# A change to a kernel

A Trainium2 kernel in raw Bass. Each change is traced through the code before it is run; then its result is given, and at the end why.

## The inputs

From the reference program:

~~~python
D_MODEL = 1024
BATCH = 1
SEQ = 512
DEPTH = 1
HEAD_DIM = 64
ATTN_HEADS = 8
ATTN_W = ATTN_HEADS * HEAD_DIM
CONV_W = 256
MEM_HEADS = 4
MEM_W = MEM_HEADS * HEAD_DIM
MIX_W = ATTN_W + CONV_W + MEM_W
N_MEM = 256
DILATED_PATTERNS = ((128, 1), (512, 4), (2048, 16))
ROPE_THETA = 500000.0
ROT_DIM = HEAD_DIM // 4
CONV_K = 31
FFN_CONV_K = 3
D_FF = 2816
IN_COLS = 3 * ATTN_W + 2 * CONV_W + MEM_W
SPLITS = (ATTN_W, 2 * ATTN_W, 3 * ATTN_W, 3 * ATTN_W + 2 * CONV_W)
NORM_EPS = 1e-6
NEG_INF = -1e30
DEPTH_2 = 2
FOX_HEADS = 8
NSA_HEADS = 8
NSA_KV_HEADS = 2
NSA_GROUP = NSA_HEADS // NSA_KV_HEADS
CMP_BLOCK = 32
CMP_STRIDE = 16
CMP_HIDDEN = 4 * HEAD_DIM
SEL_BLOCK = 64
SEL_TOPK = 16
WINDOW = 512
Q_BLOCK = 128
ROPE_DIM = HEAD_DIM // 4
D_FF_2 = 4 * D_MODEL
RMS_EPS = 1e-6
FORGET_BIAS_INIT = 3.0
FORCE_SCORE = 1e6
NEG_BIG = -1e30
FOX_W = FOX_HEADS * HEAD_DIM
NSA_W = NSA_HEADS * HEAD_DIM
KV_W = NSA_KV_HEADS * HEAD_DIM
D_IN = sum(SPLITS_2)
def setup_inputs(seed=0):
    out = dict(first_inputs(seed))
    for name, value in second_inputs(seed + 1).items():
        if name != "x":
            out[name + "_2"] = value
    return out
def setup_inputs(seed=0):
    import zlib
    import numpy as np
    out = dict(_drawn_inputs(seed))
    spreads = {}
    factors = {'mix_norm_g': 6.98,
     'mem_norm_g': 8.0,
     'q_norm_g': 8.0,
     'k_norm_g': 8.0,
     'mq_norm_g': 8.0,
     'mk_norm_g': 8.0,
     'conv_dw_b': 4.167,
     'conv_ln_g': 6.126,
     'conv_ln_b': 7.287,
     'ffn_norm_g': 3.717,
     'ffn_dw_b': 3.722,
     'norm_mix_2': 7.44,
     'b_forget_2': 5.378,
     'cmp_pos_2': 8.0,
     'cmp_b1_2': 8.0,
     'cmp_b2_2': 8.0,
     'norm_mlp_2': 3.831,
     'norm_final_2': 2.867}
    for name, (base, spread) in spreads.items():
        noise = np.random.default_rng([zlib.crc32(name.encode()), seed]).standard_normal(out[name].shape)
        drawn = base * np.exp(spread * noise) if base else spread * noise
        out[name] = __import__('jax').numpy.asarray(drawn.astype(out[name].dtype))
    for name, factor in factors.items():
        out[name] = (out[name] * factor).astype(out[name].dtype)
    return out
~~~

## The kernel

This version passes the check below. Parts that the changes do not touch are left out, as marked.

~~~python
import numpy as np
import concourse.bass as bass
from concourse import mybir
from contextlib import ExitStack
P = 128
S = 512
D = 1024
DC = D // P
HD = 64
NMEM = 256
CONV_K, CONV_W = 31, 256
HALO = CONV_K // 2
FF1, FF2 = 2816, 4096
LAYERS = 2
CMP_LEN, CMP_STEP = 32, 16
NCMP = (S - CMP_LEN) // CMP_STEP + 1
EPS = 1e-6
BIG = 1e30
TT = S // P
# ... lines 20 to 45 left out
def build(nc, xT, memT, positions, wstream, params, fconst, bconst, lncount, trig2, out):
# ... lines 47 to 50 left out
    with ctx:
        KIB = 1024
        base = 16512
        def at(name, shape, dtype, offset):
            return nc.alloc_sbuf_tensor_at(name, [P, *shape], dtype, offset=base + offset)
# ... lines 56 to 63 left out
        R = 84 * KIB
# ... lines 65 to 67 left out
        v1 = at("v1", [TT, 512], f32, R + 24 * KIB)
        qm = at("qm", [2, S], f32, R + 32 * KIB)
        km = at("km", [2, NMEM], f32, R + 36 * KIB)
        vm = at("vm", [2, 256], f32, R + 40 * KIB)
        conv_in = at("conv_in", [2, S + 2 * HALO], f32, R + 42 * KIB)
        lnr = at("lnr", [TT], f32, R + 59 * KIB)
        lni = at("lni", [TT], f32, R + 59 * KIB + 64)
        wake = at("wake", [S], bf16, R + 86 * KIB)
        sqc = at("sqc", [2, S], f32, R + 83 * KIB)
        lny = at("lny", [2, S], f32, R + 83 * KIB)
        sqm = at("sqm", [2, NMEM], f32, R + 83 * KIB)
        accm = at("accm", [NMEM], f32, R + 85 * KIB)
        conv_acc = at("conv_acc", [2, S], f32, R + 47 * KIB)
# ... lines 81 to 92 left out
        mix_hi = at("mix_hi", [DC, S], f32r, R)
        mix_lo = at("mix_lo", [DC, S], f32r, R + 16 * KIB)
# ... lines 95 to 121 left out
        ya_hi = at("ya_hi", [4, S], f32r, R + 68 * KIB)
        ya_lo = at("ya_lo", [4, S], f32r, R + 76 * KIB)
        yn_hi = at("yn_hi", [4, S], f32r, R + 52 * KIB)
        yn_lo = at("yn_lo", [4, S], f32r, R + 60 * KIB)
        mt = at("mt", [2, S], f32, R + 84 * KIB)
        hid_hi = at("hid_hi", [16, S], f32r, R)
        hid_lo = at("hid_lo", [16, S], f32r, R + 32 * KIB)
        sq = at("sq", [2, S], f32, T)
        rt = at("rt", [S], f32, T + 4 * KIB)
        ri = at("ri", [S], f32, T + 6 * KIB)
        tmp = at("tmp", [3, S], f32, T + 8 * KIB)
        t1 = at("t1", [S], f32, T + 14 * KIB)
        acc = t1
        mid_b = at("mid_b", [S], bf16, T + 6 * KIB)
# ... lines 136 to 141 stand in the diff
        par = at("par", [NPAR], f32, Q)
        Q += (NPAR * 4 + 31) // 32 * 32
        fc = at("fc", [5 * P + S + 96], f32, Q)
        Q += (5 * P + S + 96) * 4
        bc = at("bc", [5 * P + 4 * 248 + 8 * P], bf16, Q)
        Q += (5 * P + 4 * 248 + 8 * P) * 2
        neg_g = at("neg_g", [2], f32, Q)
        zero = at("zero", [1], f32, Q + 32 + 1024 + 512)
        cols = at("cols", [4, 64], f32, Q + 32)
        cmpc = at("cmpc", [4, TT, 8], f32, Q + 32 + 1024)
# ... lines 152 to 154 left out
        ident, rot, headmean, mean1024, mean256 = (fc[:, i * P:(i + 1) * P] for i in range(5))
# ... lines 156 to 161 left out
        def pcol(name, i=0, n=1):
            a = PAR[name][0] + i
            return par[:, a:a + n]
        ps = [ctx.enter_context(nc.psum_tensor(f"bank{i}", [P, S], f32)) for i in range(8)]
# ... lines 166 to 178 left out
        qk_sq, qk_sum, qk_var, qk_rt, qk_ri, qk_wide, qk_row, qk_raw, qk_final, rope_sum = (
            sem(n) for n in ("qk_sq", "qk_sum", "qk_var", "qk_rt", "qk_ri", "qk_wide", "qk_row", "qk_raw", "qk_final",
# ... lines 181 to 185 left out
        scored, row_min, row_exp, row_sum, p_scaled, p_turned, p_kept, pv_done = (
            sem(n) for n in ("scored", "row_min", "row_exp", "row_sum", "p_scaled", "p_turned", "p_kept",
                             "pv_done"))
        conv_taps, ln_sum, ln_centred, ln_sq, ln_rt, ln_full, ln_hi, ln_lo = (
            sem(n) for n in ("conv_taps", "ln_sum", "ln_centred", "ln_sq", "ln_rt", "ln_full", "ln_hi", "ln_lo"))
        ln_ri, ln_row = sem("ln_ri"), sem("ln_row")
        o_hi, o_lo = sem("o_hi"), sem("o_lo")
# ... lines 193 to 207 left out
        def tile(kind, i, block, n, bank=None):
# ... lines 209 to 213 left out
        for n, (kind, i) in enumerate(IN1_ORDER):
            IN1.append(tile(kind, i, B_IN1 + n, 1, n if n < 4 else (n - 4) % 3))
        QK = {t: e for e, t in enumerate(t for t in IN1 if tiles[t][0] in ("q", "k", "qm", "km"))}
# ... lines 217 to 220 left out
        OUT1 = [tile("add", m, B_OUT1 + m, 1) for m in range(DC)]
# ... lines 222 to 263 left out
        U1 = ([("b1", 2 * p + r, t) for p in range(4) for t in range(TT) for r in range(2)]
              + [("mem", 2 * p + r, t) for p in range(2) for t in range(TT) for r in range(2)])
        UF = [("fox", 2 * p + r, t) for p in range(4) for both in ((0, 3), (1, 2)) for t in both for r in range(2)]
        UN = [(k, p + 4 * r, t) for p in range(4) for both in ((0, 3), (1, 2)) for k in ("sel", "win")
              for t in both for r in range(2)]
        units, FIRST = list(U1), {"b1": 0}
        for l in range(LAYERS):
            FIRST["fox", l] = len(units)
            units += [u + (l,) for u in UF]
            FIRST["nsa", l] = len(units)
            units += [u + (l,) for u in UN]
        NU = len(units)
        def width(u):
            kind, _, t = units[u][:3]
            return S if kind == "b1" else NMEM if kind == "mem" else P * (t + 1)
        LIN_OF = {FIRST["fox", l]: l for l in range(LAYERS)}
        GATED = ("sel", "win")
        def col_of(u):
            return (u + 16) % 64
        def s_bank(u):
            first = (2, 7, 0, 1) if units[u][3:] == (0,) else (0, 1, 2, 7)
            return ps[first[u % 4]]
        def in_place(u):
# ... lines 287 to 309 stand in the diff
        @block.sync
        def _(sp):
            sp.dma_start(w_raw[:, 0, :], wstream[0]).then_inc(w_loaded[0], 16)
            for n in range(4):
                sp.dma_start(x[:, 2 * n:2 * n + 2, :], xT[:, 2 * n:2 * n + 2, :]).then_inc(x_loaded[n], 16)
            for s in range(1, RING):
                sp.dma_start(w_raw[:, s, :], wstream[s]).then_inc(w_loaded[s], 16)
            sp.dma_start(mem_x[:, :, :], memT).then_inc(mem_loaded, 16)
# ... lines 318 to 346 left out
        def _(pool):
# ... lines 348 to 369 left out
            for n, (b0, b1) in enumerate(RUNS):
                split_run(b0, b1)
                if b1 < NBLOCKS:
                    with pool.Fori(0, 4) as turn:
                        for j in range(6):
                            slot, loads = (b1 + j) % RING, turn * 2 + ((b1 + j) // RING + 1)
                            if j in (0, 3):
                                pool.wait_ge(w_loaded[slot], loads * 16)
                                pool.wait_ge(w_split, turn * 6 + (b1 + j))
# ... lines 379 to 383 left out
        def _(pe):
            last_on_bank = {}
            def linear(t, hi, lo, cols_, chunks, ready=None, first_chunk=0, last=True, base=0, part=None):
                kind, i, block_, n, bank, _, _ = tiles[t]
                c0, c1 = part or (0, chunks)
                if c0 == 0:
                    if bank in last_on_bank:
                        pe.wait_ge(*took(last_on_bank[bank]))
                    last_on_bank[bank] = t
                for c in range(c0, c1):
                    b_, j = block_ + (c + base) // 8, (c + base) % 8
                    if j == 0 or c == 0:
                        pe.wait_ge(w_split, b_ + 1)
                    if ready is not None:
                        pe.wait_ge(ready[0], ready[1] + c + 1)
                    wh, wl = w_hi[:, b_ % RING, j * P:(j + 1) * P], w_lo[:, b_ % RING, j * P:(j + 1) * P]
                    a_h, a_l = hi[:, first_chunk + c, 0:cols_], lo[:, first_chunk + c, 0:cols_]
                    nc.tensor.matmul(ps[bank][:, 0:cols_], wh, a_h, start=c == 0, stop=False)
                    nc.tensor.matmul(ps[bank][:, 0:cols_], wh, a_l, start=False, stop=False)
                    mm = nc.tensor.matmul(ps[bank][:, 0:cols_], wl, a_h, start=False, stop=c == chunks - 1)
                    if last and (j == 7 or c == chunks - 1):
                        mm.then_inc(blocks_done, 1)
            def linear_w1(t, half):
                _, n, block_, _, bank, _, _ = tiles[t]
                kv, b_, q = n // 2, block_ + 3 * half, 2 * (n % 2) + half
                pe.wait_ge(w_split, b_ + 1)
                for c in range(4 * q, 4 * q + 4):
                    rows, j = slice(64 * (c % 2), 64 * (c % 2) + 64), c % 4
                    mm = nc.tensor.matmul(ps[bank][rows, kv * 256:(kv + 1) * 256], cmp_g[:, kv, c, :],
                                          w_raw[:, b_ % RING, j * 256:(j + 1) * 256], start=c < 2, stop=c >= 14)
                mm.then_inc(blocks_done, 1)
            def fold_w1(l, kv):
                pe.wait_ge(w1_kept, 2 * l + kv + 1)
                for f in range(2):
                    a_ = P + (2 * kv + f) * 2 * NCMP
                    mm = nc.tensor.matmul(ps[4][:, a_:a_ + 2 * NCMP], w1sum[:, f * P:(f + 1) * P], fold,
                                          start=True, stop=True)
                mm.then_inc(w1_folded, 1)
            def norm_rows(n):
                pe.wait_ge(norm_acc, adds_before(n + 1))
                if n == 2:
                    pe.wait_ge(qk_final, len(QK))
# ... lines 426 to 428 left out
            def norm_mean_half(n, part, cols_=S):
# ... lines 430 to 438 left out
                src = (sq if n != 1 else sqm)[:, last, :] if part else (acc if n != 1 else accm)[:, :]
                for t in range(cols_ // P):
                    mm = nc.tensor.matmul(ps[7][:, t:t + 1], src[:, t * P:(t + 1) * P], mean1024[:, 0:1],
                                          start=part == t == 0, stop=part == 1 and t == cols_ // P - 1)
                return mm
            def norm_mean(n, cols_=S):
                norm_mean_half(n, 0, cols_)
                norm_mean_half(n, 1, cols_).then_inc(norm_sum, 1)
# ... lines 447 to 449 left out
            def norm_spread(n, cols_=S):
                pe.wait_ge(norm_ri, 2 if n else 1)
                for t in range(cols_ // P):
                    col = ri[:, t:t + 1]
                    mm = nc.tensor.matmul(ps[7][:, t * P:(t + 1) * P], bass.AP(col.tensor, col.offset, [col.ap[0], [0, P]]),
                                          ident, start=True, stop=True)
                mm.then_inc(norm_row, 1)
# ... lines 457 to 462 left out
            def turn_tile(src, bank, n, rows=P):
                for t in range(n):
                    mm = nc.tensor.transpose(ps[bank][:, t * rows:(t + 1) * rows], src[0:rows, t * P:(t + 1) * P],
                                             ident[0:rows, 0:rows])
                return mm
            def rotate(n, src, cols_=S):
# ... lines 469 to 472 left out
                nc.tensor.matmul(ps[5][:, 0:cols_], rot, src, start=True, stop=True).then_inc(rotated, 1)
            def scores(i, u0, freed, n=2):
                kind = units[i][0]
                for u in range(i, i + n):
                    _, h, t = units[u][:3]
                    w = width(u)
                    if u - u0 < 4:
                        pe.wait_ge(*freed[u - u0])
                    elif in_place(u - 4):
                        pe.wait_ge(p_scaled, u - 3)
                    else:
                        pe.wait_ge(row_min if units[u - 4][0] == "b1" else row_exp, u - 3)
                    if kind == "fox":
                        nc.tensor.matmul(s_bank(u)[:, 0:w], headsel[0:96, h, :], c3[0:96, 0:w], start=True, stop=False)
                for u in range(i, i + n):
                    _, h, t = units[u][:3]
                    w = width(u)
                    r = slice(HD * (u % 2), HD * (u % 2) + HD)
                    if kind == "b1":
                        q_, k_ = q1[r, h // 2, t * P:(t + 1) * P], k1[r, h // 2, :]
                    elif kind == "mem":
                        q_, k_ = qm[r, h // 2, t * P:(t + 1) * P], km[r, h // 2, :]
                    elif kind == "fox":
                        q_, k_ = qa[r, h // 2, t * P:(t + 1) * P], ka[r, h // 2, 0:w]
                    else:
                        q_ = qb[r, h % 4, t * P:(t + 1) * P]
                        k_ = ksw[r, 0 if kind == "sel" else 1, 0:w]
                    mm = nc.tensor.matmul(s_bank(u)[:, 0:w], q_, k_, start=kind != "fox", stop=True)
                    mm.then_inc(scored, 1)
            def turn(j, u0):
                for u in (j, j + 1):
                    pe.wait_ge(p_scaled, u + 1)
                    if u - 2 >= u0:
                        pe.wait_ge(p_kept, u - 1)
                    for c in range(width(u) // P):
# ... lines 508 to 529 stand in the diff
                t2 = units[j + 2][2]
                pe.wait_ge(p_kept, j + 4)
                if kind != "win":
                    pe.wait_ge(o_lo, outputs_before(j))
                held, keys = turned(j), (va if kind == "fox" else vsw[:, 0 if kind == "sel" else 1, :, :])
                for c in range(t2 + 1):
                    for r in range(2):
                        first = h * HD if kind == "fox" else 0
                        v_ = keys[:, c, first + r * HD:first + (r + 1) * HD]
                        rows = slice(HD * r, HD * r + HD)
                        if c <= t:
                            nc.tensor.matmul(ps[6][rows, 0:2 * P], v_, held[:, r:4:2, c * P:(c + 1) * P],
                                             start=c == 0 and kind != "win", stop=False)
                        else:
                            mm = nc.tensor.matmul(ps[6][rows, P:2 * P], v_, held[:, 2 + r, c * P:(c + 1) * P],
                                                  start=False, stop=kind == "fox" and c == t2)
                if kind == "win":
                    for r in range(2):
                        mm = nc.tensor.matmul(ps[6][HD * r:HD * r + HD, 0:2 * P], vbd[:, r, (h % 4) * HD:(h % 4 + 1) * HD],
                                              cprobT[:, t:t2 + 1:t2 - t, r * P:(r + 1) * P], start=False, stop=True)
# ... lines 550 to 566 stand in the diff
                    if g == 0:
                        turn(j, u0)
                        scores(j + 2, u0, freed)
                    elif g == 1:
                        scores(j, u0, freed)
                        scores(j + 2, u0, freed)
                        turn(j - 2, u0)
                    else:
                        turn(j - 4, u0)
                        scores(j, u0, freed, 4)
                        turn(j - 2, u0)
# ... lines 578 to 583 left out
                turn(un - 4, u0)
# ... lines 585 to 588 left out
                pe.wait_ge(c_kept, TT * (LIN_OF[u0] + 1))
                linear(gate_tiles[0], hn_hi, hn_lo, S, DC)
                group_values(un - 4)
                for g in range(1, 17):
# ... lines 593 to 599 left out
                    if g < 16:
                        linear(gate_tiles[g], hn_hi, hn_lo, S, DC)
                        group_values(j)
                    else:
                        pe.wait_ge(o_lo, outputs_before(un))
                        linear(mix[0], ya_hi, ya_lo, S, 4, last=False)
                        group_values(j)
                        linear(mix[1], ya_hi, ya_lo, S, 4, last=False)
            def conv_mean():
                pe.wait_ge(conv_taps, 2 * CONV_K)
                for c in range(2):
                    mm = nc.tensor.matmul(ps[3][:, :], mean256, conv_acc[:, c, :], start=c == 0, stop=c == 1)
                mm.then_inc(ln_sum, 1)
            def conv_variance():
                pe.wait_ge(ln_sq, 2)
                for t in range(TT):
                    for c in range(2):
# ... lines 617 to 631 stand in the diff
                    pe.wait_ge(*took(last_on_bank[3]))
                else:
                    pe.wait_ge(c_kept, done)
                nc.tensor.matmul(ps[3][:, 0:8 * NCMP], identb, cmask[:, t, :], start=True, stop=False)
                for pair in range(4):
                    both = ps[3][:, 0:8 * NCMP].rearrange("p (g s n) -> p g s n", g=2, s=4)[:, :, pair, :]
                    mm = nc.tensor.matmul(both, qb[:, pair, t * P:(t + 1) * P], kc[:, :, :], start=False, stop=pair == 3)
                mm.then_inc(c_scored, 1)
            def compressed_turn(u0, t):
                pe.wait_ge(c_prob, TT * LIN_OF[u0] + t + 1)
                for g in range(2):
                    mm = nc.tensor.transpose(ps[3][:, g * P:(g + 1) * P],
                                             cprob[:, 4 * g:4 * g + 4, :].rearrange("p a b -> p (a b)"), ident)
                mm.then_inc(c_turned, 1)
            pe.wait_ge(wake_set, 1)
            for _ in range(WAKE):
                nc.tensor.matmul(ps[3][:, :], wake[:, 0:P], wake[:, :], start=True, stop=True)
            first_free = [took(IN1[19]), took(IN1[20]), took(IN1[21]), (qk_final, len(QK))]
            for i in range(len(IN1) + 2):
                if i < len(IN1):
# ... lines 652 to 660 left out
                    elif i == len(IN1) - 1:
# ... lines 662 to 664 left out
                        pe.wait_ge(qk_final, QK[IN1[15]] + 1)
# ... lines 666 to 678 left out
                if 0 <= i - 1 < len(IN1):
                    t = IN1[i - 1]
                    w = tokens(t)
                    if t in QK:
                        pe.wait_ge(qk_sq, QK[t] + 1)
                        if QK[t]:
                            pe.wait_ge(qk_ri, QK[t])
                        for c in range(w // P):
                            mm = nc.tensor.matmul(ps[4][:, 2 * c:2 * c + 2], sq[:, QK[t] % 2, c * P:(c + 1) * P],
                                                  headmean[:, 0:P:HD], start=True, stop=True)
                        mm.then_inc(qk_sum, 1)
                    if t in ROPE:
                        pe.wait_ge(qk_raw, QK[t] + 1)
# ... lines 692 to 698 left out
                        turn_tile(vt1[:, TURNED[t] % 2, :], 6, w // P).then_inc(v_turned, 1)
                if 0 <= i - 2 < len(IN1) and IN1[i - 2] in QK:
                    t = IN1[i - 2]
                    e = QK[t]
                    pe.wait_ge(qk_wide, e + 1)
                    if e:
                        pe.wait_ge(qk_final, e)
                    else:
# ... lines 707 to 716 stand in the diff
                linear(t, mix_hi, mix_lo, S, DC)
            linear_pair(UP1[0], UP1[1], (norm_lo, 2 * DC), 2)
            for t in UP1[2:]:
                linear(t, hn_hi, hn_lo, S, DC)
            for n, t in enumerate(DN1):
                linear(t, hid1_hi, hid1_lo, S, 22, (ff_lo, 0) if n == 0 else None)
            roped_n, v_done = len(ROPE), len(TURNED)
            for l in range(LAYERS):
# ... lines 725 to 729 left out
                def finish(m):
# ... lines 731 to 737 left out
                    if kind == "v":
                        pe.wait_ge(*took(t))
                        pe.wait_ge(v_kept, v_done)
                        turn_tile(sq[:, v_done % 2, :], 6, TT).then_inc(v_turned, 1)
                        v_done += 1
                for i in range(len(jobs) + 2):
# ... lines 744 to 776 left out
                    if i == 2:
                        pe.wait_ge(*took(jobs[0]))
                        turn_tile(fgs[:, :], 4, TT, 32).then_inc(fg_turned, 1)
                    if i == 7:
                        pe.wait_ge(fg_log, l + 1)
                        for t in range(TT):
                            mm = nc.tensor.matmul(ps[4][0:8, t * P:S], lf[:, t, :], tri[:, 0:S - t * P],
                                                  start=t == 0, stop=t == TT - 1)
                        mm.then_inc(fg_cum, 1)
                    if i == 15:
                        pe.wait_ge(*took(ph["cmp"][1]))
                        for g in range(2):
                            for f in range(2):
                                mm = nc.tensor.matmul(ps[4][:, g * NCMP:(g + 1) * NCMP], pcol(f"w2_k{l}", f * P, P),
                                                      hidc[:, 0, f, g * NCMP:(g + 1) * NCMP], start=f == 0, stop=f == 1)
                        mm.then_inc(cmp_out, 1)
# ... lines 793 to 797 left out
                    if i == 25:
                        pe.wait_ge(*took(ph["cmp"][3]))
                        pe.wait_ge(v_kept, v_done)
                        for g in range(2):
                            for f in range(2):
                                mm = nc.tensor.matmul(ps[6][0:NCMP, g * HD:(g + 1) * HD],
                                                      hidc[:, 1, f, g * NCMP:(g + 1) * NCMP],
                                                      pcol(f"w2_v{l}", f * HD, HD), start=f == 0, stop=f == 1)
                        mm.then_inc(cmp_out, 1)
                pe.wait_ge(cmp_kept, 2 * l + 1)
                u0, u1 = FIRST["fox", l], FIRST["nsa", l] + len(UN)
                attend(u0, FIRST["nsa", l], first_free, ph["gates"], [pair[0] for pair in ph["mix"]])
                for m in range(DC):
# ... lines 811 to 813 left out
                    if m == 0:
                        pe.wait_ge(o_lo, outputs_before(u1))
# ... lines 816 to 841 left out
        def _(act):
# ... lines 843 to 845 left out
            def norm_first(n, src, hi):
                for c in range(DC):
# ... lines 848 to 851 left out
                    A(hi[:, c, :], src[:, c, :], ACT.Identity, scale=pcol(NORM_G[n], c)).then_inc(norm_hi, 1)
                    if n == 0 and c % 2 == 1:
                        if c > 1:
                            act.wait_ge(norm_lo, c - 1)
                        A(ps[5][:, :], src[:, c, :], ACT.Identity, scale=pcol(NORM_G[n], c)).then_inc(norm_gx, 1)
            def norm_first_squares(n, src):
                for c in range(DC):
# ... lines 859 to 862 left out
                    A(first_sq(c) if n == 0 else mem_sq(c), src[:, c, :], ACT.Square).then_inc(norm_sq, 1)
            def norm_first_root(n, cols_=S):
                act.wait_ge(norm_sum, n + 1)
                A(rt[:, 0:cols_ // P], ps[7][:, 0:cols_ // P], ACT.Sqrt, bias=pcol("eps")).then_inc(norm_rt, 1)
            def norm(n, src):
                for c in range(DC):
# ... lines 869 to 873 left out
                    A(sq[:, c % 2, :], src[:, c, :], ACT.Square).then_inc(norm_sq, 1)
                act.wait_ge(norm_sum, n + 1)
                A(rt[:, 0:TT], ps[7][:, 0:TT], ACT.Sqrt, bias=pcol("eps")).then_inc(norm_rt, 1)
            def norm_ahead(n, ts_):
                for c in range(DC):
                    act.wait_ge(dve_took, tiles[ts_[c]][6])
                    A(hn_hi[:, c, :], x[:, c, :], ACT.Identity, scale=pcol(NORM_G[n], c)).then_inc(norm_hi, 1)
# ... lines 881 to 886 left out
                A(rt[:, :], ps[7][:, :], ACT.Sqrt, bias=pcol("eps")).then_inc(norm_rt, 1)
            def exp_row(u):
                kind, w = units[u][0], width(u)
                act.wait_ge(row_min, u + 1)
                src = srow[:, u % 4, :] if kind == "b1" else s_bank(u)[:, 0:w]
                k = col_of(u)
                ins = A(exponentials(u), src, ACT.Exp, scale=-1.0, bias=cols[:, 0, k:k + 1], accum_out=cols[:, 1, k:k + 1])
                if kind not in GATED:
                    ins.then_inc(row_exp, 1)
                else:
                    ins.then_inc(row_sum, 1)
                    act.wait_ge(row_sum, sum(1 for v in units[:u + 1] if v[0] in GATED))
                    _, h, t = units[u][:3]
                    a_ = 3 * h + (1 if kind == "sel" else 2)
                    A(cols[:, 3, k:k + 1], cols[:, 1, k:k + 1], ACT.Copy, scale=gates[:, t, a_:a_ + 1]).then_inc(row_exp, 1)
            def keep_turned(u):
# ... lines 903 to 914 stand in the diff
                    if g:
                        keep_turned(j - 4)
                        keep_turned(j - 3)
                    if g % 2:
                        compressed_exp(u0, g // 2)
                    if g == 8:
                        compressed_keep(u0, 3)
                    exp_row(j)
                    exp_row(j + 1)
                    if g:
                        keep_turned(j - 2)
                        keep_turned(j - 1)
                    if g in (2, 4, 6):
                        compressed_keep(u0, g // 2 - 1)
                    exp_row(j + 2)
                    exp_row(j + 3)
# ... lines 931 to 950 left out
            def compressed_keep(u0, t):
                act.wait_ge(c_turned, TT * LIN_OF[u0] + t + 1)
# ... lines 953 to 964 left out
            for i in range(len(IN1) + 1):
                if i == len(IN1) - 1:
                    for c in range(2):
                        act.wait_ge(ln_centred, c + 1)
                        A(sqc[:, c, :], conv_acc[:, c, :], ACT.Square).then_inc(ln_sq, 1)
                    act.wait_ge(ln_sum, 2)
                    A(lnr[:, :], ps[3][:, 0:TT], ACT.Sqrt, bias=pcol("eps")).then_inc(ln_rt, 1)
# ... lines 972 to 981 left out
                if i < len(IN1):
                    t = IN1[i]
                    kind, idx, _, _, bank = tiles[t][:5]
# ... lines 985 to 990 left out
                    elif t in QK:
# ... lines 992 to 996 left out
                        if t in ROPE:
                            if ROPE[t] >= 2:
                                act.wait_ge(rotated, ROPE[t] - 1)
                            A(tmp[:, ROPE[t] % 2, :], ps[bank][:, :], ACT.Identity,
                              scale=neg_g[:, 0:1] if kind == "q" else pcol("k_g")).then_inc(qk_raw, 1)
                        elif kind == "qm":
                            A(qm[:, idx, :], ps[bank][:, :], ACT.Identity, scale=neg_g[:, 1:2]).then_inc(qk_raw, 1)
                        else:
                            A(km[:, idx, :], ps[bank][:, 0:w], ACT.Identity, scale=pcol("mk_g")).then_inc(qk_raw, 1)
# ... lines 1006 to 1013 left out
                if 1 <= i:
# ... lines 1015 to 1017 left out
                    if t in QK:
# ... lines 1019 to 1028 left out
                        col = cols[:, 1, half]
                        A(tmp[:, 2, 0:w].rearrange("p (n d) -> p n d", d=HD),
                          bass.AP(col.tensor, col.offset, [col.ap[0], [1, n8], [0, HD]]), ACT.Copy).then_inc(qk_wide, 1)
# ... lines 1032 to 1043 left out
            for c in range(2):
                act.wait_ge(ln_full, c + 1)
                A(lny[:, c, :], lny[:, c, :], ACT.Silu, bias=pcol("ln_b", c)).then_inc(act_chain, 1)
                act.wait_ge(act_chain, c + 1)
                A(mix_hi[:, 4 + c, :], lny[:, c, :], ACT.Copy).then_inc(ln_hi, 1)
            norm_ahead(2, OUT1)
            for j in range(22 + 1):
                for k in range(2):
                    if j < 22:
# ... lines 1053 to 1057 left out
                        A(yrow[:, (2 * j + k) % 4, :], ps[tiles[t][4]][:, :], ACT.Identity, scale=pcol("ffn_w", 3 * ch + 1),
                          bias=pcol("ffn_b", ch)).then_inc(ff_lin, 1)
# ... lines 1060 to 1067 left out
            for l in range(LAYERS):
# ... lines 1069 to 1072 left out
                for i in range(len(jobs) + 1):
                    if i < len(jobs):
                        t = jobs[i]
                        kind, idx, _, _, bank = tiles[t][:5]
# ... lines 1077 to 1080 left out
                        src = ps[bank]
                        if kind == "kz":
                            A(ka[:, idx, :], src[:, :], ACT.Copy).then_inc(act_took, 1)
                        elif kind == "v":
                            vi = v_done + V_SEQ[idx]
                            act.wait_ge(v_turned, vi - 1)
                            A(sq[:, vi % 2, :], src[:, :], ACT.Copy).then_inc(act_took, 1)
                        elif kind == "gate":
                            A(fgs[0:32, :], src[0:32, :], ACT.Identity, bias=par[0:32, PAR[f"fgate_b{l}"][0]:PAR[f"fgate_b{l}"][0] + 1]).then_inc(act_took, 1)
# ... lines 1090 to 1109 left out
                    if i >= 2 and tiles[jobs[i - 2]][0] == "w1" and tiles[jobs[i - 2]][1] % 2:
# ... lines 1111 to 1115 left out
                        for f in range(2):
                            a_ = P + (2 * kv + f) * 2 * NCMP
                            A(hidc[:, kv, f, :], ps[4][:, a_:a_ + 2 * NCMP], ACT.Gelu_apprx_tanh,
                              bias=pcol(f"b1_{'kv'[kv]}{l}", f)).then_inc(w1_took, 1)
# ... lines 1120 to 1145 left out
        def _(dve):
# ... lines 1147 to 1160 left out
            def norm_inverse(n, cols_=S):
                dve.wait_ge(norm_rt, n + 1)
                V.reciprocal(ri[:, 0:cols_ // P], rt[:, 0:cols_ // P]).then_inc(norm_ri, 1)
# ... lines 1164 to 1176 left out
            def norm_low(n, src, hi, lo, chunks):
                for c in chunks:
                    dve.wait_ge(norm_hi, DC * n + c + 1)
                    V.scalar_tensor_tensor(out=lo[:, c, :], in0=src[:, c, :], scalar=pcol(NORM_G[n], c),
                                           in1=hi[:, c, :].bitcast(f32), op0=ALU.mult, op1=ALU.subtract).then_inc(norm_lo, 1)
# ... lines 1182 to 1187 left out
            def conv_tap():
# ... lines 1189 to 1193 left out
                src, w = conv_in[:, c, k:k + S], pcol("conv_w", c * CONV_K + k)
                run = ps[3][:, :]
                if k == 0:
                    dve.wait_ge(*took(IN1[2 * c]))
                    dve.wait_ge(par_loaded, 16)
                    if c:
                        dve.wait_ge(conv_taps, n)
                    ins = V.tensor_scalar(run, src, w, pcol("conv_b", c), ALU.mult, ALU.add)
                else:
                    dve.wait_ge(conv_taps, n)
# ... lines 1204 to 1215 stand in the diff
                mn = cmpc[:, 0, t, :]
                link(V.tensor_reduce(mn, sc, AX.X, ALU.min))
                mnb = bass.AP(mn.tensor, mn.offset, [mn.ap[0], [1, 8], [0, NCMP]])
                V.tensor_tensor(crow[:, 0:8 * NCMP].rearrange("p (h n) -> p h n", h=8), sc, mnb,
                                ALU.subtract).then_inc(c_shift, 1)
            def compressed_scale(u0, t):
                dve.wait_ge(c_exp, TT * LIN_OF[u0] + t + 1)
                pr = cprob[:, :, 0:NCMP]
                link(V.tensor_reduce(cmpc[:, 1, t, :], pr, AX.X, ALU.add))
                if t == 0:
                    vb = bass.AP(valid0.tensor, valid0.offset, [valid0.ap[0], [0, 8], [1, NCMP]])
# ... lines 1227 to 1230 left out
                wb = bass.AP(w_.tensor, w_.offset, [w_.ap[0], [1, 8], [0, NCMP]])
                V.tensor_tensor(pr, pr, wb, ALU.mult).then_inc(c_prob, 1)
            def minima(i):
                for u in (i, i + 1):
                    kind, h, t = units[u][:3]
                    w, mn = width(u), cols[:, 0, col_of(u):col_of(u) + 1]
                    dve.wait_ge(scored, u + 1)
                    if kind == "b1":
                        V.tensor_tensor_reduce(out=srow[:, u % 4, :], in0=s_bank(u)[:, :], in1=lnc[:, t, :], scale=1.0,
                                               scalar=3e38, op0=ALU.add, op1=ALU.min, accum_out=mn).then_inc(row_min, 1)
                    elif kind == "mem":
                        V.tensor_reduce(mn, s_bank(u)[:, 0:w], AX.X, ALU.min).then_inc(row_min, 1)
                    else:
                        V.tensor_tensor_reduce(out=s_bank(u)[:, 0:w], in0=s_bank(u)[:, 0:w], in1=causal[:, S - w:S], scale=1.0,
                                               scalar=3e38, op0=ALU.add, op1=ALU.min, accum_out=mn).then_inc(row_min, 1)
            def scale_rows(j):
                kind, h, t = units[j][:3]
                k = col_of(j)
                r, total = cols[:, 2, k:k + 2], cols[:, 3 if kind in GATED else 1, k:k + 2]
                dve.wait_ge(row_exp, j + 2)
                link(V.reciprocal(r, total))
                for u in (j, j + 1):
                    V.tensor_scalar(prow[:, u % 4, 0:width(u)], exponentials(u), r[:, u - j:u - j + 1], None,
                                    ALU.mult).then_inc(p_scaled, 1)
# ... lines 1255 to 1275 stand in the diff
                    if g:
                        minima(j)
                    minima(j + 2)
                    if g:
                        scale_rows(j)
                    if g >= 2:
                        write_output(j - 8, *group_output(j - 8), 2 * P)
                    if g % 2 == 0 and g < 8:
# ... lines 1284 to 1286 left out
                    scale_rows(j + 2)
# ... lines 1288 to 1360 left out
            for i in range(len(IN1) + 2):
# ... lines 1362 to 1368 left out
                if i == 20:
                    dve.wait_ge(ln_sum, 1)
                    for c in range(2):
                        V.tensor_tensor(conv_acc[:, c, :], conv_acc[:, c, :], ps[3][:, :], ALU.subtract).then_inc(ln_centred, 1)
                if i == 21:
                    minima(0)
                if i == 22:
                    dve.wait_ge(ln_rt, 1)
                    V.reciprocal(lni[:, :], lnr[:, :]).then_inc(ln_ri, 1)
# ... lines 1378 to 1387 left out
                if 0 <= i - 1 < len(IN1) and IN1[i - 1] in QK:
                    t = IN1[i - 1]
                    kind, idx, _, _, bank = tiles[t][:5]
                    if t in ROPE:
                        n = ROPE[t]
                        part = (t1, ri)[n % 2]
# ... lines 1394 to 1399 left out
                        V.tensor_tensor(part[:, :], ps[5][:, :], part[:, :], ALU.add).then_inc(rope_sum, 1)
# ... lines 1401 to 1418 left out
                if 0 <= i - 2 < len(IN1) and IN1[i - 2] in QK:
# ... lines 1420 to 1423 left out
                    if t in ROPE:
                        n = ROPE[t]
                        part = (t1, ri)[n % 2]
                        dve.wait_ge(rope_sum, n + 1)
                        if kind == "q":
                            V.tensor_tensor(q1[:, idx, :], ps[7][:, :], part[:, :], ALU.mult).then_inc(qk_final, 1)
                        else:
                            V.tensor_tensor(k1[:, idx, :], ps[7][:, :], part[:, :], ALU.mult).then_inc(qk_final, 1)
                    elif kind == "qm":
                        dve.wait_ge(qk_raw, e + 1)
                        V.tensor_tensor(qm[:, idx, :], ps[7][:, :], qm[:, idx, :], ALU.mult).then_inc(qk_final, 1)
# ... lines 1435 to 1447 left out
            for j in range(22 + 1):
                for k in range(2):
# ... lines 1450 to 1462 left out
                    if j < 22:
                        t = UP1[2 * j + k]
                        ch, y, src = j + 22 * k, yrow[:, (2 * j + k) % 4, :], ps[tiles[t][4]]
# ... lines 1466 to 1472 left out
            for l in range(LAYERS):
# ... lines 1474 to 1485 left out
                for i in range(len(jobs) + 2):
                    if 0 <= i - 2 < len(jobs) and tiles[jobs[i - 2]][0] in ("qr", "kr"):
                        t = jobs[i - 2]
                        kind, idx, _, _, bank = tiles[t][:5]
# ... lines 1490 to 1522 left out
                    if i < len(jobs) and tiles[jobs[i]][0] == "cmp":
                        kv = tiles[jobs[i]][1]
                        dve.wait_ge(*took(jobs[i]))
                        for g in range(2):
                            src = cmp_t[:, g, 0:1]
                            src = bass.AP(src.tensor, src.offset, [src.ap[0], [2, 16], [CMP_STEP, NCMP]])
# ... lines 1529 to 1569 left out
                    if i == 19:
                        dve.wait_ge(cmp_rot, l + 1)
                        for g in range(2):
# ... lines 1573 to 1576 left out
                            rows = slice(64 * g, 64 * g + 64)
# ... lines 1578 to 1627 left out
    at = {"ga": (glu, 0, 256), "gg": (glu, 128, 256), "q": (w, 0, P), "k": (w, 512, P), "v": (w, 1024, P),
          "qm": (w, 2048, P), "km": (kvm, 0, P), "vm": (kvm, 256, P)}
    out = []
    for kind, n in IN1_ORDER:
# ... lines 1632 to 1663 left out
        at, w = PAR[name]
# ... lines 1665 to 1701 left out
def _constants():
# ... lines 1703 to 1715 left out
    both = ((p[:, None] % 64 == n[None, :]) & (n[None, :] < 2 * NCMP)).astype(f)
# ... lines 1717 to 1722 left out
    sel = np.zeros((P, 8, P), f)
    for h in range(8):
        for part in (0, 32, 64):
# ... lines 1726 to 1756 left out
~~~

## The check

Each version is built for the chip and then run in the instruction-level simulator with its race detector on. The run must end, and the outputs must be finite and agree with the reference within bounds. A version can fail by a data race, a semaphore race, a deadlock, NaN or inf, wrong values, a read of memory that it has not written, or a refusal by the build. The simulator fills memory that was never written with NaN and refuses most reads of bytes that still belong to an earlier tile.

## Change 1, to the kernel above

~~~diff
--- before.py
+++ after.py
@@ -136,6 +136,7 @@
         prow = at("prow", [4, S], f32, T)
         pT = at("pT", [4, S], f32, T + 8 * KIB)
         pT2 = at("pT2", [4, S], f32, R + 16 * KIB)
+        pT1 = at("pT1", [4, S], f32, R + 75 * KIB)
         yrow = at("yrow", [4, S], f32, T)
         yout = at("yout", [DC, S], f32, 52 * KIB)
         Q = T + 16 * KIB
@@ -287,23 +288,20 @@
             return units[u][0] in GATED
         def exponentials(u):
             return s_bank(u)[:, 0:width(u)] if in_place(u) else prow[:, u % 4, 0:width(u)]
-        def output(u):
+        def group_output(u):
             kind, h, t = units[u][:3]
-            cols_ = slice(t * P, (t + 1) * P)
+            t2 = units[u + 2][2]
             if kind in ("b1", "mem"):
-                c = h // 2 + (6 if kind == "mem" else 0)
-                return mix_hi[:, c, cols_], mix_lo[:, c, cols_]
-            raise AssertionError(kind)
-        def group_output(u):
-            _, h, t = units[u][:3]
-            t2 = units[u + 2][2]
-            both, row = ((ya_hi, ya_lo), h // 2) if units[u][0] == "fox" else ((yn_hi, yn_lo), h % 4)
+                both, row = (mix_hi, mix_lo), h // 2 + (6 if kind == "mem" else 0)
+            else:
+                both, row = ((ya_hi, ya_lo), h // 2) if kind == "fox" else ((yn_hi, yn_lo), h % 4)
             return [y[:, row, :].rearrange("p (t n) -> p t n", n=P)[:, t:t2 + 1:t2 - t, :] for y in both]
         def turned(u):
+            if u < len(U1):
+                return pT1 if u // 4 % 2 else pT
             return pT2 if units[u][0] == "fox" and (u - FIRST["fox", units[u][3]]) // 4 % 2 else pT
         def outputs_before(u):
-            pairs = sum(1 for v in range(0, u, 2) if units[v][0] in ("b1", "mem"))
-            return pairs + sum(1 for v in range(0, u, 4) if units[v][0] in ("fox", "win"))
+            return sum(1 for v in range(0, u, 4) if units[v][0] != "sel")
         RUNS = [(RING, B_L + TURNS), (B_L + TURNS + 24, B_L + LAYER_BLOCKS + TURNS),
                 (B_L + LAYER_BLOCKS + TURNS + 24, NBLOCKS)]
         block = ctx.enter_context(nc.Block())
@@ -508,22 +506,16 @@
                         mm = nc.tensor.transpose(ps[4 + u % 2][:, c * P:(c + 1) * P],
                                                  prow[:, u % 4, c * P:(c + 1) * P], ident)
                     mm.then_inc(p_turned, 1)
-            def values(j):
-                kind, _, t = units[j][:3]
-                n = width(j) // P
-                pe.wait_ge(p_kept, j + 2)
-                if kind != "win" and j:
+            def wide_values(j):
+                kind, h, t = units[j][:3]
+                keys, n, held = v1 if kind == "b1" else vm, width(j) // P, turned(j)
+                pe.wait_ge(p_kept, j + 4)
+                if j:
                     pe.wait_ge(o_lo, outputs_before(j))
                 for c in range(n):
-                    for u in (j, j + 1):
-                        h = units[u][1]
-                        rows = slice(HD * (u - j), HD * (u - j) + HD)
-                        if kind == "b1":
-                            v_ = v1[:, c, h * HD:(h + 1) * HD]
-                        elif kind == "mem":
-                            v_ = vm[:, c, h * HD:(h + 1) * HD]
-                        mm = nc.tensor.matmul(ps[6][rows, 0:P], v_, pT[:, u % 4, c * P:(c + 1) * P],
-                                              start=c == 0, stop=c == n - 1)
+                    for r in range(2):
+                        mm = nc.tensor.matmul(ps[6][HD * r:HD * r + HD, 0:2 * P], keys[:, c, (h + r) * HD:(h + r + 1) * HD],
+                                              held[:, r:4:2, c * P:(c + 1) * P], start=c == 0, stop=c == n - 1)
                 mm.then_inc(pv_done, 1)
             def group_values(j):
                 kind, h, t = units[j][:3]
@@ -550,17 +542,32 @@
                 if kind != "sel":
                     mm.then_inc(pv_done, 1)
             def attend_first(u1, freed):
-                for i in range(0, u1 + 6, 2):
-                    if 0 < i < u1:
-                        if units[i] == ("mem", 0, 0):
-                            pe.wait_ge(qk_final, len(QK))
-                        scores(i, 0, freed)
-                    if 0 <= i - 4 < u1:
-                        turn(i - 4, 0)
-                    if i >= 6:
-                        values(i - 6)
-                    for n in (i, i + 1):
-                        between1(n)
+                for g in range(u1 // 4 + 2):
+                    j = 4 * g
+                    if j < u1 and units[j] == ("mem", 0, 0):
+                        pe.wait_ge(qk_final, len(QK))
+                    if g == 0:
+                        scores(2, 0, freed)
+                        scores(4, 0, freed)
+                        turn(0, 0)
+                    elif g == 1:
+                        scores(6, 0, freed)
+                        turn(2, 0)
+                    elif j < u1:
+                        turn(j - 4, 0)
+                        scores(j, 0, freed, 4)
+                        turn(j - 2, 0)
+                    elif j == u1:
+                        turn(j - 4, 0)
+                        pe.wait_ge(row_exp, u1 - 1)
+                        linear(OUT1[0], mix_hi, mix_lo, S, DC, (o_lo, 4), part=(0, 4))
+                        turn(j - 2, 0)
+                    else:
+                        linear(OUT1[1], mix_hi, mix_lo, S, DC, part=(0, 4))
+                    if g >= 2:
+                        wide_values(j - 8)
+                    if g == 1:
+                        spread_ln()
             def attend(u0, un, freed, gate_tiles, mix):
                 for g in range(8):
                     j = u0 + 4 * g
@@ -617,15 +624,14 @@
                         mm = nc.tensor.matmul(ps[3][:, t:t + 1], sqc[:, c, t * P:(t + 1) * P], mean256[:, 0:1],
                                               start=c == 0, stop=c == 1)
                 mm.then_inc(ln_sum, 1)
-            def between1(i):
-                if i == 4:
-                    pe.wait_ge(ln_ri, 1)
-                    for t in range(TT):
-                        col = lni[:, t:t + 1]
-                        mm = nc.tensor.matmul(ps[3][:, t * P:(t + 1) * P],
-                                              bass.AP(col.tensor, col.offset, [col.ap[0], [0, P]]), ident,
-                                              start=True, stop=True)
-                    mm.then_inc(ln_row, 1)
+            def spread_ln():
+                pe.wait_ge(ln_ri, 1)
+                for t in range(TT):
+                    col = lni[:, t:t + 1]
+                    mm = nc.tensor.matmul(ps[3][:, t * P:(t + 1) * P],
+                                          bass.AP(col.tensor, col.offset, [col.ap[0], [0, P]]), ident,
+                                          start=True, stop=True)
+                mm.then_inc(ln_row, 1)
             def compressed_scores(u0, t):
                 done = TT * LIN_OF[u0] + t
                 if t == 0:
@@ -707,10 +713,8 @@
                         pe.wait_ge(norm_cols, 2)
                     turn_tile(tmp[:, 2, :], 7, tokens(t) // P).then_inc(qk_row, 1)
             attend_first(len(U1), first_free)
-            for t in OUT1[0:2]:
-                linear(t, mix_hi, mix_lo, S, DC, (o_lo, 12), part=(0, 4))
             pe.wait_ge(ln_lo, 2)
-            pe.wait_ge(o_lo, 24)
+            pe.wait_ge(o_lo, 12)
             for t in OUT1[0:2]:
                 linear(t, mix_hi, mix_lo, S, DC, part=(4, DC))
             for t in OUT1[2:]:
@@ -903,12 +907,15 @@
                 act.wait_ge(p_turned, u + 1)
                 A(turned(u)[:, u % 4, 0:width(u)], ps[4 + u % 2][:, 0:width(u)], ACT.Copy).then_inc(p_kept, 1)
             def attend_first(u1):
-                for i in range(0, u1 + 4, 2):
-                    for r in range(2):
-                        if i >= 4:
-                            keep_turned(i - 4 + r)
-                        if 0 < i < u1:
-                            exp_row(i + r)
+                for g in range(u1 // 4 + 1):
+                    j = 4 * g
+                    for k in (0, 2):
+                        if g:
+                            keep_turned(j - 4 + k)
+                            keep_turned(j - 3 + k)
+                        if 0 < j + k < u1:
+                            exp_row(j + k)
+                            exp_row(j + k + 1)
             def attend(u0, un, gate_tiles):
                 for g in range(9):
                     j = u0 + 4 * g
@@ -1204,12 +1211,11 @@
                     ins = V.scalar_tensor_tensor(out=conv_acc[:, c, :] if k == CONV_K - 1 else run, in0=src,
                                                  scalar=w, in1=run, op0=ALU.mult, op1=ALU.add)
                 ins.then_inc(conv_taps, 1)
-            def between1(i):
-                if i == 6:
-                    dve.wait_ge(ln_row, 1)
-                    for c in range(2):
-                        V.scalar_tensor_tensor(out=lny[:, c, :], in0=conv_acc[:, c, :], scalar=pcol("ln_g", c),
-                                               in1=ps[3][:, :], op0=ALU.mult, op1=ALU.mult).then_inc(ln_full, 1)
+            def normalise_conv():
+                dve.wait_ge(ln_row, 1)
+                for c in range(2):
+                    V.scalar_tensor_tensor(out=lny[:, c, :], in0=conv_acc[:, c, :], scalar=pcol("ln_g", c),
+                                           in1=ps[3][:, :], op0=ALU.mult, op1=ALU.mult).then_inc(ln_full, 1)
             def compressed_shift(u0, t):
                 dve.wait_ge(c_scored, TT * LIN_OF[u0] + t + 1)
                 sc = ps[3][:, 0:8 * NCMP].rearrange("p (h n) -> p h n", h=8)
@@ -1255,21 +1261,27 @@
             def write_output(j, hi, lo, n):
                 dve.wait_ge(pv_done, outputs_before(j) + 1)
                 src = ps[6][:, 0:n]
-                if len(hi.shape) == 3:
-                    src = src.rearrange("p (h n) -> p h n", n=P)
+                src = src.rearrange("p (h n) -> p h n", n=P)
                 V.tensor_copy(hi, src).then_inc(o_hi, 1)
                 dve.wait_ge(o_hi, outputs_before(j) + 1)
                 V.tensor_tensor(lo, src, hi.bitcast(f32), ALU.subtract).then_inc(o_lo, 1)
             def attend_first(u1):
-                for i in range(0, u1 + 6, 2):
-                    if 0 < i < u1:
-                        minima(i)
-                    if 0 <= i - 2 < u1:
-                        scale_rows(i - 2)
-                    for n in (i, i + 1):
-                        between1(n)
-                    if i >= 6:
-                        write_output(i - 6, *output(i - 6), P)
+                for g in range(u1 // 4 + 2):
+                    j = 4 * g
+                    if j < u1:
+                        if g:
+                            minima(j)
+                        else:
+                            scale_rows(j)
+                        minima(j + 2)
+                        if g:
+                            scale_rows(j)
+                    if g >= 2:
+                        write_output(j - 8, *group_output(j - 8), 2 * P)
+                    if j < u1:
+                        scale_rows(j + 2)
+                    if g == 2:
+                        normalise_conv()
             def attend(u0, un, gate_tiles):
                 for g in range(9):
                     j = u0 + 4 * g
~~~

### Trace

**Step 1. Hunks in order.**
- Allocation: new `pT1`, [4,512] f32, 8 KiB at R+75..R+83 KiB.
- Helpers: `output` goes; `group_output` now covers b1/mem on `mix_hi`/`mix_lo`; `turned` alternates pT/pT1 in U1; `outputs_before` counts groups of four.
- PE: `values` becomes `wide_values` (bank 6, 256 columns, `p_kept`, `o_lo`, `pv_done`).
- PE `attend_first`: loop over groups, with the first halves of OUT1[0] and OUT1[1] moved inside.
- PE `between1` becomes `spread_ln` (bank 3, `ln_row`).
- PE tail: the two linears go; `o_lo` wait 24 becomes 12.
- ACT `attend_first`: grouped keep/exp order.
- DVE `normalise_conv` replaces `between1`; `write_output` always views three dims; `attend_first` regrouped.

**Step 2. Counts.** U1 holds 4·4·2 = 32 b1 units and 2·4·2 = 16 mem units, so u1 = 48 and there are 12 groups. `outputs_before` gives 0 at 0, 1 at 4, 12 at 48. UF has 32 units and UN 64, both multiples of four, and each UN foursome is all `sel` or all `win`. Previously U1 added 24 and now adds 12; `pv_done`, `o_hi` and `o_lo` fall by the same amount, since each `wide_values` and each `write_output` increments once per group. Later waits through `outputs_before` stay consistent, and the literal 24 became 12.

**Step 3. Operand shapes.** In a group the units are (t,r0), (t,r1), (t+1,r0), (t+1,r1). `held[:, r:4:2, c*P:(c+1)*P]` is therefore [128,2,128], matching 256 output columns: t first, then t2. `group_output` has t2-t = 1, giving [128,2,128], and `src` is viewed alike. Head h is even, so `(h + r)*HD` is the head of unit j+r. For mem, n = 256/128 = 2 and `vm` has two chunks. Output is 1 KiB of one bank. The r halves fall in different quadrants, so each `start=c == 0` clears only its own bits, as the Trainium skill's PSUM page gives the zero region.

**Step 4. First trips, is there a cycle of waits?**
- PE g=0: `scores(2)` waits `freed[2]` and `freed[3]`; `scores(4)` waits `row_min` 1 and 2, met by `minima(0)` at i == 21; `turn(0)` waits `p_scaled` 1, 2.
- DVE g=0: `scale_rows(0)` waits `row_exp` 2; the old loop also skipped exp 0, 1, which are done earlier in left-out lines. `minima(2)` needs scored 4; `scale_rows(2)` needs `row_exp` 4, given by ACT g=0 with exp 2, 3.
- g=1: PE `scores(6)` needs `row_min` 3, 4; `turn(2)` needs `p_kept` 1, 2 from ACT's keep 0, 1. DVE `minima(4)` and `minima(6)` need scored 6 and 8. ACT exp 6, 7 follow keep 2, 3, which need `p_turned` 4. No edge points back.
- g=2: PE turn(4), `scores(8, .., 4)` with `row_min` 5..8, turn(6), then `wide_values(0)` with `p_kept` 4. DVE runs `minima(8)`, `minima(10)`, `scale_rows(8)`, `write_output(0)` with `pv_done` 1, then `scale_rows(10)`. `turn(6)` needs `p_scaled` 8, from DVE g=1. The chain closes.

**Step 5. Middle trip at the b1/mem change.** PE g=8 waits `qk_final`, then scores 32..35 wait `row_min` 29..32. At g=9, scores 36..39 need `row_exp` 33..36. Exp 34, 35 sit behind keep 30, 31, hence `p_turned` 32, issued by `turn(30)` at g=8. DVE g=8 has finished `minima(34)`. `write_output(24)` needs `wide_values(24)`, at the end of PE g=8. It runs through.

**Step 6. Last trips.** At g=12 PE does `turn(44)`, waits `row_exp` 47 (exp 46 at ACT g=11, behind keep 43, behind PE g=11), and does OUT1[0] chunks with `o_lo` 5, 6, 7, 8. Chunk c needs 2c+2 group outputs: 2, 4, 6, 8. Each wait is sufficient, and group 7's output is at DVE g=9. Then `turn(46)`, and `wide_values(40)` with `o_lo` 10 from DVE g=11. At g=13 OUT1[1] is followed by `wide_values(44)`, with `o_lo` 11 and `p_kept` 48. Chunks 0..3 give no `blocks_done`, because j is below 7.

The default banks of OUT1 are in left-out lines. If they are among the score banks 0..2, `row_exp` 47 covers units 44..46; for OUT1[1], `turn(46)` has waited `p_scaled` 48, so every score bank is read.

**Step 7. Is pT or pT1 overwritten early?** `keep_turned` waits only `p_turned`. Group G writes the buffer that group G-2 used. `wide_values` of G-2 is at PE trip G, while `turn(4G)` is at trip G+1 (for G=2: trips 2 and 3). The tensor engine page says matmuls complete in program order, so `p_turned` of group G implies those reads are done.

**Step 8. prow, srow and banks 4 to 6.** exp u+4 writes `prow[:, u % 4]` after `keep_turned(u)` on every ACT trip, so the transpose has read it. `minima` of group g writes `srow` after `scale_rows(4g-2)` waited `row_exp` 4g, so all four old rows were read. `turn` waits `p_kept` for its bank. Bank 6 is held by `pe.wait_ge(o_lo, outputs_before(j))`; its first use comes after `p_kept` 4, later than the IN1 work on ACT and DVE.

**Step 9. Shared bytes of mix.** `mix_lo` chunks 6, 7 are R+28..R+32 and overlap `v1` chunks 2, 3. The mem output waits for a mem `pv_done`, after all b1 value matmuls. Places of q1 and k1 are left out; if they overlap `mix` rows 0..3, the first write of row p waits for `wide_values` at trip 2p+2, when all scores of p have been issued and completed before it on PE. That is sufficient.

**Step 10. LN path.** `spread_ln` at g=1 waits `ln_ri`, given at DVE i == 22 before `attend_first`. Bank 3's old readers precede that. `normalise_conv` at g=2 waits `ln_row`. It writes `lny` over `sqc`, whose PE reads precede `ln_sum` 2. ACT consumes `ln_full` only afterwards. No cycle.

**Step 11. Bytes of pT1.** It ends exactly at R+83, where `sqc`/`lny` start. `ya_hi` and `ya_lo` overlap it but belong to later layers, written by DVE after the last U1 `pv_done`. `conv_acc`, `conv_in` and `lnr` lie below R+60. Tensors in lines 81 to 92 and 95 to 121, such as `srow` and `lnc`, have unprinted addresses, so an overlap there cannot be excluded or shown.

**Step 12. Weighing.** No printed line yields a fault. The riskiest access is ACT's write of the alternating pT/pT1; it is closed by `p_turned` from a transpose queued after the old `wide_values`. The remaining doubt is pT1's unseen neighbours and OUT1's banks. The forecast is a pass.

Verdict before the run: it passes the check (chance of passing: 86 in 100).

### Result

The version passed the check. It also gave the right result on a Trainium2 chip.

## Why change 1 passed

A near version failed with a data race:

~~~text
PsumBankConflict: PSUM bank conflict (core 0): PE WRITE(bank2) and the earlier Activation READ(bank2) both use PSUM bank 2, partitions 0-31, and nothing orders them: the earlier instruction is Activation instruction #216 and engine PE is only synchronized with Activation instructions through #215.
Prior Instruction I-12787 : ACT Activation wait:S[row_min]>=47 out=[dt.float32@prow_123_set+1024:[[2048, 128], [1, 256]], dt.float32@cols_134_set+126:[[256, 128], [1, 1]]] in=[dt.float32@bank2_set:[[512, 128], [1, 256]], dt.float32@cols_134_set+62:[[256, 128], [1, 1]], -1, 0] func=ActivationFunctionType.Exp  update:S[row_exp]++1
[cut]
~~~

From that version to this one:

~~~diff
--- before.py
+++ after.py
@@ -560,4 +560,5 @@
                     elif j == u1:
                         turn(j - 4, 0)
+                        pe.wait_ge(row_exp, u1 - 1)
                         linear(OUT1[0], mix_hi, mix_lo, S, DC, (o_lo, 4), part=(0, 4))
                         turn(j - 2, 0)
~~~

The most exposed place is OUT1[0], whose first half moved into the attention loop. Its matmuls write a bank that scores still use.

In the near version the message names PE WRITE(bank2) against an ACT Exp reading bank2 with `wait:S[row_min]>=47`. That is unit 46: `act.wait_ge(row_min, u + 1)`, column 62 = `(u + 16) % 64`, and prow offset 1024, row 46 % 4 = 2. For a mem unit the Exp reads `s_bank(u)`, and `(0, 1, 2, 7)` gives bank 2. The PE write is OUT1[0]: between the scores of unit 46 and `turn(j - 2, 0)`, whose `p_scaled` wait orders that Exp, every other PE write goes to banks 4 to 7.

Without that line, PE had only `turn(j - 4, 0)` before it, which waits `p_scaled` 45 and 46. `scale_rows(44)` gives those after `row_exp` 46, which covers Exp up to unit 45 only, so unit 46 is unordered. The `o_lo` waits 5 to 8 concern older groups.

`pe.wait_ge(row_exp, u1 - 1)` waits for 47, that is units 0 to 46. OUT1[1] comes after `turn(j - 2, 0)`, whose `p_scaled` 48 rests on `row_exp` 48.

The rule comes from the message, and the Trainium skill's PSUM page agrees: two engines on one bank and quadrant need an ordering.

The trace in hindsight. The forecast was right. Step 6 decided it: it found that `row_exp` 47 covers units 44 to 46, and that OUT1[1] follows `p_scaled` 48. Step 6 left OUT1's banks open; the near version's message puts OUT1[0] on bank 2, inside the range it considered. Step 12 ranked the pT/pT1 alternation as riskiest, although the near version broke at the bank of step 6. Step 9 (places of q1 and k1) and step 11 (neighbours of pT1) rested on left-out lines; the pass shows no reported fault there in the simulator, and the chip run gave the right result.

To carry over. When a matmul into a PSUM bank is moved ahead of the end of a loop whose units use that bank, find the last unit on the bank and check that the waits before the matmul count its reader, not just the unit pair before it.
